# Hybrid layer of bidirectional gated linear attention and state-space scans

A Trainium2 kernel in Tile, and a series of changes to it. Each change is traced through the code, then its result is given.

The kernel works on nine blocks of 256 tokens in eight sections that alternate between a gated-linear-attention head ("g") and a state-space group ("s"). Section 0 normalises each block and stores it in `uD`; later sections reload it, split it into F32R high and low parts, and project it with `mm3`, which sums three matmul products per k step in a `pj` bank. Generators such as `gla_first`, `ssd_first_a`, `ssd_first_b` and `final` sit in `workers`, and each `tick()` after a projection group emits their code up to the next `yield`. Tiles share a fixed number of slots per tag, taken in the order in which the code first writes them, and the framework inserts the waits between engines and DMAs. `fmin` records how close the decays come to the floor, and `gla_exact` holds a form of the attention without that clamp.

## The inputs

The reference program's inputs, by name, type and shape:

~~~text
x_prompt: float32 [1, 2048, 1024]
x_sample: float32 [1, 256, 1024]
p_prompt: float32 [1, 1, 2048, 256]
p_sample: float32 [1, 1, 256, 256]
norm_g: float32 [1, 1024]
w_in: float32 [1, 1024, 6208]
w_gla_gate: float32 [1, 2, 16, 512]
b_gla_gate: float32 [1, 2, 512]
gla_onorm_g: float32 [1, 256]
conv_w: float32 [1, 5, 2048]
conv_b: float32 [1, 2048]
dt_bias: float32 [1, 2, 16]
a_log: float32 [1, 2, 16]
d_skip: float32 [1, 16]
ssd_norm_g: float32 [1, 1024]
w_out: float32 [1, 2048, 1024]
w_ple_gate: float32 [1, 1024, 1024]
w_ple_proj: float32 [1, 256, 1024]
ple_norm_g: float32 [1, 1024]
final_norm_g: float32 [1024]
~~~

## The kernel

This version passes the check below. Parts that the changes do not touch are left out, as marked.

~~~python
import math
from contextlib import ExitStack
import concourse.bass as bass
import concourse.tile as tile
from concourse import mybir
from concourse._compat import with_exitstack
F32 = mybir.dt.float32
F32R = mybir.dt.float32r
AF = mybir.ActivationFunctionType
ALU = mybir.AluOpType
PSUM = bass.MemoryType.PSUM
DRAM = bass.MemoryType.DRAM
P = 128
T = 256
C = 128
NBP, NBS = 8, 1
NB = NBP + NBS
NT = NB * T
KT = 8
NH = 4
EPS = 1e-6
TAU = 16.0
QS = 128 ** -0.5
CLAMP = -40.0 * TAU
@with_exitstack
def hybrid(ctx, tc, xT, pT, wsec, wsmall, wlast, wproj, wgate, bgate, norm_g, gla_g,
# ... lines 27 to 29 left out
    const = ctx.enter_context(tc.tile_pool(name="const", bufs=1))
    dram = ctx.enter_context(tc.tile_pool(name="scratch", bufs=1, space=DRAM))
    wpool = ctx.enter_context(tc.tile_pool(name="wpool", bufs=1))
    upool = ctx.enter_context(tc.tile_pool(name="upool", bufs=1))
    pp = ctx.enter_context(tc.tile_pool(name="pp", bufs=1, space=PSUM))
    def bank(tag, shape, name):
        return pp.tile(shape, F32, name=name, tag=tag, bufs=3 if tag == "pj" else 5)
    uD = [dram.tile([P, KT, T], F32, name=f"uD{b}") for b in range(NB)]
    lrD = [dram.tile([96, T], F32, name=f"lrD{b}") for b in range(NB)]
    laD = [dram.tile([NH, P, 2, T], F32, name=f"laD{b}") for b in range(NB)]
    fbD = [dram.tile([32, T], F32, name=f"fbD{b}") for b in range(NB)]
    ebD = [dram.tile([32, T], F32, name=f"ebD{b}") for b in range(NB)]
    mixD = [dram.tile([8, P, 2, T], F32, name=f"mixD{b}") for b in range(NB)]
    ssD = [dram.tile([8, 1, T], F32, name=f"ssD{b}") for b in range(NB)]
    zD = [dram.tile([P, 2, T], F32, name=f"zD{b}") for b in range(NB)]
    UD = [[dram.tile([P, 2, T], F32, name=f"UD{b}_{q}") for q in range(2)] for b in range(NB)]
    SbD = [dram.tile([2, P, T], F32, name=f"SbD{b}") for b in range(NB)]
    hD = [dram.tile([P, KT, T], F32, name=f"hD{b}") for b in range(NB)]
    h1D = [dram.tile([P, KT, T], F32, name=f"h1D{b}") for b in range(NB)]
    ident = const.tile([P, P], F32, name="ident")
# ... lines 50 to 52 left out
    ones = const.tile([P, P], F32, name="ones")
    ve.memset(ones, 1.0)
    mask = const.tile([P, 2, C], F32, name="mask")
# ... lines 56 to 60 left out
    floor = const.tile([P, C], F32, name="floor")
    ve.memset(floor, CLAMP)
    zero = const.tile([P, C], F32, name="zero")
    ve.memset(zero, 0.0)
    fmin = const.tile([P, 2], F32, name="fmin")
    ve.memset(fmin, 0.0)
    eps = const.tile([P, 1], F32, name="eps")
    ve.memset(eps, EPS)
    eps4 = const.tile([P, 1], F32, name="eps4")
    ve.memset(eps4, 4.0 * EPS)
    def vec(name, src, shape, scale=None):
        t = const.tile(shape, F32, name=name)
# ... lines 73 to 87 left out
    aneg = const.tile([32, 1], F32, name="aneg")
    sc.activation(aneg, alog, AF.Exp)
    ve.tensor_scalar(aneg, aneg, -1.0, None, ALU.mult)
    dirm = const.tile([32, 2], F32, name="dirm")
# ... lines 92 to 96 left out
    tm = const.tile([P, 2 * NB, 96], F32, name="tm")
    def split(raw, hi, lo, hi_eng, lo_eng):
        copy(hi_eng, hi, raw)
        lo_eng.tensor_tensor(lo, raw, hi.bitcast(F32), ALU.subtract)
    def copy(eng, dst, src):
        if eng is sc:
            sc.activation(dst, src, AF.Copy)
        else:
            eng.tensor_copy(dst, src)
    def walloc(tag, shape, name, bufs, dt):
        return wpool.tile(shape, dt, name=name, tag=tag, bufs=bufs)
    def load_w(src, tag, alloc=None):
        halves = []
        for kh in range(2):
            raw = upool.tile([P, 4, T], F32, name=f"wr_{tag}_{kh}", tag="uraw", bufs=2)
            sy.dma_start(raw, src[kh])
            hi, lo = ((alloc or walloc)(f"w{q}", [P, 4, T], f"w{q}_{tag}_{kh}", 8, F32R) for q in ("h", "l"))
            split(raw, hi, lo, sc, ve)
            halves.append((hi, lo))
        return halves
    def new_u(name):
        return [tuple(upool.tile([P, 4, T], F32R, name=f"{name}_{q}{kh}", tag=f"u{q}", bufs=3)
                      for q in ("h", "l")) for kh in range(2)]
    def load_u(src, name, hi_eng):
        u = new_u(name)
        for kh in range(2):
            raw = upool.tile([P, 4, T], F32, name=f"{name}_r{kh}", tag="uraw", bufs=2)
            sy.dma_start(raw, src[:, 4 * kh:4 * kh + 4, :])
            split(raw, u[kh][0], u[kh][1], hi_eng, po)
        return u
    def mm3(outs, lhs, rhs, nk=KT):
        for k in range(nk):
            (lh, ll), (rh, rl) = lhs(k), rhs(k)
            te.matmul(outs, lhsT=lh, rhs=rh, start=(k == 0), stop=False, skip_group_check=True)
            te.matmul(outs, lhsT=lh, rhs=rl, start=False, stop=False, skip_group_check=True)
            te.matmul(outs, lhsT=ll, rhs=rh, start=False, stop=(k == nk - 1), skip_group_check=True)
    def wcols(w, f):
        return lambda k: tuple(t[:, k % 4, f * P:(f + 1) * P] for t in w[k // 4])
    def wfull(w):
        return lambda k: tuple(t[:, k % 4, :] for t in w[k // 4])
    def ucols(u, c=None):
        if c is None:
            return lambda k: tuple(t[:, k % 4, :] for t in u[k // 4])
        return lambda k: tuple(t[:, k % 4, c * C:(c + 1) * C] for t in u[k // 4])
    def proj_f(w, u, name):
        ps = bank("pj", [P, 2, T], name)
        for f in range(2):
            mm3(ps[:, f, :], wcols(w, f), ucols(u))
        return ps
    def proj_t(w, u, name):
        ps = bank("pj", [P, 2, T], name)
        for c in range(2):
            mm3(ps[:, c, :], ucols(u, c), wfull(w))
        return ps
    def rstd(ss, r, n, e):
        sc.activation(r, ss, AF.Sqrt, bias=e[:, 0:1], scale=1.0 / n)
        ve.reciprocal(r, r)
    def sum_k(sq, s, eng):
        eng.tensor_tensor(sq[:, 0:4, :], sq[:, 0:4, :], sq[:, 4:8, :], ALU.add)
        eng.tensor_tensor(sq[:, 0:2, :], sq[:, 0:2, :], sq[:, 2:4, :], ALU.add)
        eng.tensor_tensor(s, sq[:, 0, :], sq[:, 1, :], ALU.add)
    def mix_block(b, half, r, name):
        u = new_u(name)
        for kh in range(2):
            raw = upool.tile([P, 4, T], F32, name=f"{name}_r{kh}", tag="uraw", bufs=2)
            sy.dma_start(raw.rearrange("p (s f) t -> p s f t", s=2),
                         mixD[b][4 * half + 2 * kh:4 * half + 2 * kh + 2].rearrange("s p f t -> p s f t"))
            for k in range(4):
                kk = 4 * kh + k
                g = g_gla[:, kk % 2:kk % 2 + 1] if half == 0 else g_ssd[:, kk:kk + 1]
                rr = r[:, kk // 2, :] if half == 0 else r[:, 0, :]
                ve.scalar_tensor_tensor(raw[:, k, :], raw[:, k, :], g, rr, ALU.mult, ALU.mult)
            split(raw, u[kh][0], u[kh][1], sc, po)
        return u
    def seq_edges(b):
        return b in (0, NBP), b in (NBP - 1, NB - 1)
    with ExitStack() as mctx:
        mp = mctx.enter_context(tc.tile_pool(name="mix", bufs=1))
        bufs = {"t4k": 5, "t2k": 11, "t1k": 6, "y1": 10, "qd": 10, "ac": 10, "U": 2, "S": 3, "xr": 2, "xc": 2, "ad": 3,
                "wg": 1, "tot": 2}
        def tmp(tag, shape, name, dt=F32):
            return mp.tile(shape, dt, name=name, tag=tag, bufs=bufs[tag])
        wsm = []
        raw = tmp("t2k", [P, KT, 64], "wsm_raw")
        sy.dma_start(raw, wsmall)
        for q in ("h", "l"):
            wsm.append(tmp("t2k", [P, KT, 64], f"wsm_{q}", F32R))
        split(raw, wsm[0], wsm[1], ve, ve)
        def prep(b):
            nm = f"p{b}"
            xs, sums = [], []
            for kh in range(2):
                x = tmp("xr", [P, 4, T], f"{nm}x{kh}")
                sy.dma_start(x, xT[b][:, 4 * kh:4 * kh + 4, :])
                sq = tmp("t4k", [P, 4, T], f"{nm}sq{kh}")
                sc.activation(sq, x, AF.Square)
                s = tmp("t1k", [P, T], f"{nm}s{kh}")
                po.tensor_tensor(sq[:, 0:2, :], sq[:, 0:2, :], sq[:, 2:4, :], ALU.add)
                po.tensor_tensor(s, sq[:, 0, :], sq[:, 1, :], ALU.add)
                xs.append(x)
                sums.append(s)
            ps = bank("pm", [P, T], nm + "ps")
            for kh in range(2):
                te.matmul(ps, lhsT=ones, rhs=sums[kh], start=(kh == 0), stop=(kh == 1))
            r = tmp("t1k", [P, T], nm + "r")
            sc.activation(r, ps, AF.Ln, bias=eps[:, 0:1], scale=1.0 / 1024.0)
            sc.activation(r, r, AF.Exp, scale=-0.5)
            u = new_u(nm + "u")
            for kh in range(2):
                x = xs[kh]
                for k in range(4):
                    ve.scalar_tensor_tensor(x[:, k, :], x[:, k, :], g_in[:, 4 * kh + k:4 * kh + k + 1], r, ALU.mult,
                                            ALU.mult)
                sy.dma_start(uD[b][:, 4 * kh:4 * kh + 4, :], x)
                split(x, u[kh][0], u[kh][1], ve, po)
            return u
        def prep_small(b, u):
            nm = f"g{b}"
            ps = bank("pj", [64, T], nm + "ps")
            mm3(ps, lambda k: (wsm[0][:, k, :], wsm[1][:, k, :]), ucols(u))
            lr = tmp("t1k", [96, T], nm + "lr", F32R)
            sc.activation(lr[32:64], ps[32:64], AF.Copy)
            sc.activation(lr[64:96], ps[32:64], AF.Copy)
            ve.tensor_tensor(lr[0:32], ps[32:64], lr[32:64].bitcast(F32), ALU.subtract)
            sy.dma_start(lrD[b], lr.bitcast(F32))
            dts = tmp("t4k", [32, 4, T], nm + "dt")
            xd, ed, fw, tl = (dts[:, k, :] for k in range(4))
            ve.tensor_scalar(xd, ps[0:32], dtb[:, 0:1], None, ALU.add)
            sc.activation(ed, xd, AF.Abs)
            sc.activation(ed, ed, AF.Exp, scale=-1.0)
            sc.activation(ed, ed, AF.Ln, bias=1.0)
            ve.scalar_tensor_tensor(ed, xd, 0.0, ed, ALU.max, ALU.add)
            st = tmp("t1k", [96, T], nm + "st")
            po.tensor_copy(st[32:64], ed)
            ad = xd
            ve.tensor_scalar(ad, ed, aneg[:, 0:1], None, ALU.mult)
            for c in range(2):
                cs = slice(c * C, (c + 1) * C)
                ve.tensor_tensor_scan(fw[:, cs], ad[:, cs], zero[0:32], 0.0, ALU.add, ALU.add)
                rev = lambda t: bass.AP(t.tensor, t[:, c * C + C - 1:c * C + C].offset, [list(t.ap[0]), [-1, C]])
                ve.tensor_tensor_scan(rev(tl), rev(ad), zero[0:32], 0.0, ALU.add, ALU.add)
            ve.tensor_scalar(tl, tl, dirm[:, 1:2], None, ALU.mult)
            ve.scalar_tensor_tensor(st[0:32], fw, dirm[:, 0:1], tl, ALU.mult, ALU.add)
            sy.dma_start(fbD[b], st[0:32])
            for c in range(2):
                cs = slice(c * C, (c + 1) * C)
                sc.activation(tl[:, cs], st[0:32, cs], AF.Exp, scale=-1.0, bias=fw[:, c * C + C - 1:c * C + C])
            ve.tensor_tensor(st[64:96], tl, ed, ALU.mult)
            ex = fw
            sc.activation(ex, st[0:32], AF.Exp)
            sy.dma_start(ebD[b], ex)
            pt = bank("pm", [P, 2, 96], nm + "pt")
            for c in range(2):
                te.transpose(pt[:, c, :], st[:, c * C:(c + 1) * C], ident[0:96, 0:96])
            ve.tensor_copy(tm[:, 2 * b:2 * b + 2, :], pt)
        class Sec:
            def __init__(self, i):
                self.i, self.kind, self.h = i, "gs"[i % 2], i // 2
                self.d1 = i % 2
                self.y1, self.qd, self.ac = {}, {}, {}
                self.S = {0: None, 1: None}
                self.E, self.xr, self.xc, self.a, self.zz = {}, {}, {}, {}, {}
                self.y1done = set()
                self.finished = False
                self.ms = self.h if self.kind == "g" else NH + self.h
                self.order = list(range(NB)) if self.d1 == 0 else list(range(NB - 1, -1, -1))
        def chunks(d):
            return (0, 1) if d == 0 else (1, 0)
        def fresh(d, b, c):
            first, last = seq_edges(b)
            return (first and c == 0) if d == 0 else (last and c == 1)
        def storage(s, b):
            nm = f"s{s.i}b{b}"
            s.y1[b] = tmp("y1", [P, 2, 2, C], nm + "y1")
            s.qd[b] = tmp("qd", [P, T], nm + "qd")
            s.ac[b] = tmp("ac", [P, 2, 4], nm + "ac")
        def state_step(s, d, b, c, a, U, nm, eng):
            old = None if fresh(d, b, c) else s.S[d]
            S = tmp("S", [P, T], nm)
# ... lines 276 to 284 left out
        def chunk_sums(cm, la, bound, op):
            for c in range(2):
# ... lines 287 to 289 left out
                ve.tensor_tensor_scan(rev(cm), rev(la), bound, 0.0, ALU.add, op)
        def gate_weights(h):
            raw = tmp("t1k", [96, 2, P], f"wgr{h}")
            po.memset(raw, 0.0)
            for q in range(3):
                for d in range(2):
                    sy.dma_start(raw[32 * q + 16 * d:32 * q + 16 * d + 16, d, :], wgate[d][:, h * P:(h + 1) * P])
            wg = tmp("wg", [96, 2, P], f"wg{h}", F32R)
            ve.tensor_copy(wg, raw)
            ve.tensor_tensor(wg[64:96], raw[64:96], wg[64:96].bitcast(F32), ALU.subtract)
            return wg
        def gla_decay(s, b, wg):
            nm = f"s{s.i}b{b}d"
            lr = tmp("t1k", [96, T], nm + "lr", F32R)
            sy.dma_start(lr.bitcast(F32), lrD[b])
            pg = bank("pm", [P, 2, T], nm + "pg")
            e = tmp("t2k", [P, 2, T], nm + "e")
            m = tmp("t2k", [P, 2, T], nm + "m")
            for d in range(2):
                bias = bg[:, d, s.h:s.h + 1]
                te.matmul(pg[:, d, :], lhsT=wg[:, d, :], rhs=lr, start=True, stop=True)
                sc.activation(e[:, d, :], pg[:, d, :], AF.Abs, bias=bias)
                ve.tensor_scalar(m[:, d, :], pg[:, d, :], bias, 0.0, ALU.add, ALU.min)
            sc.activation(e, e, AF.Exp, scale=-1.0)
            sc.activation(e, e, AF.Ln, bias=1.0)
            po.tensor_tensor(m, m, e, ALU.subtract)
            sy.dma_start(laD[b][s.h], m)
            cm = e
            chunk_sums(cm, m, floor, ALU.max)
            ve.tensor_tensor(fmin, fmin, cm[:, 0, C - 1::C], ALU.min)
            ve.tensor_tensor(fmin, fmin, cm[:, 1, 0::C], ALU.min)
            E = tmp("t2k", [P, 2, T], nm + "E")
            sc.activation(E, cm, AF.Exp, scale=1.0 / TAU)
            sc.activation(m, cm, AF.Exp, scale=-1.0 / TAU)
            s.E[b] = (E, m)
# ... lines 325 to 344 left out
        def gla_first(s):
            d1, d2 = s.d1, 1 - s.d1
            for b in s.order:
                while b not in s.a:
                    yield
                nm = f"s{s.i}b{b}f"
                v = s.a[b]
                qt, q1, kt, kh = s.E.pop(b)
                pa = bank("pm", [P, 2, 2, C], nm + "pa")
                for c in range(2):
                    for d in range(2):
                        cs = slice(c * C, (c + 1) * C)
                        te.matmul(pa[:, c, d, :], lhsT=kt[:, d, cs], rhs=qt[d][:, cs], start=True, stop=True,
                                  skip_group_check=True)
                am = tmp("t2k", [P, 2, 2, C], nm + "am")
                ve.tensor_tensor(am, pa, mask.unsqueeze(1).to_broadcast([P, 2, 2, C]), ALU.mult)
                att = tmp("t1k", [P, 2, C], nm + "att")
                po.tensor_tensor(att, am[:, :, 0, :], am[:, :, 1, :], ALU.add)
                pt = bank("pm", [P, 2, 2, C], nm + "pt")
                for d in range(2):
                    for c in range(2):
                        te.transpose(pt[:, d, c, :], kh[:, d, c * C:(c + 1) * C], ident)
                kT = tmp("t2k", [P, 2, 2, C], nm + "kT")
                sc.activation(kT, pt, AF.Copy)
                yield
                py = bank("pm", [P, 2, 2, C], nm + "py")
                U = tmp("U", [P, 2, T], nm + "U")
                for c in chunks(d1):
                    cs = slice(c * C, (c + 1) * C)
                    pu = bank("pm", [P, 2, T], f"{nm}pu{c}")
                    for d in (d1, d2):
                        te.matmul(pu[:, d, :], lhsT=kT[:, d, c, :], rhs=v[:, c, :], start=True, stop=True,
                                  skip_group_check=True)
                    inter = not fresh(d1, b, c)
                    for f in range(2):
                        te.matmul(py[:, c, f, :], lhsT=v[:, c, f * P:(f + 1) * P], rhs=att[:, c, :], start=True,
                                  stop=not inter, skip_group_check=True)
                        if inter:
                            te.matmul(py[:, c, f, :], lhsT=s.S[d1][:, f * P:(f + 1) * P], rhs=q1[:, cs], start=False,
                                      stop=True, skip_group_check=True)
                    state_step(s, d1, b, c, s.ac[b][:, c, 1:2], pu[:, d1, :], f"{nm}S{c}", ve)
                    sc.activation(U[:, c, :], pu[:, d2, :], AF.Copy)
                    if c == chunks(d1)[1]:
                        sc.activation(s.y1[b], py, AF.Copy)
                        sy.dma_start(UD[b][s.i % 2], U)
                        s.y1done.add(b)
                    yield
        def ssd_raw(s, b, j, ps):
            if j == 0:
                s.xr[b] = tmp("xr", [P, 4, T + 4], f"xr{s.i}_{b}")
            xr = s.xr[b]
            sc.activation(xr[:, 2 * j:2 * j + 2, 2:T + 2], ps, AF.Copy)
            if j == 0:
                return
            first, last = seq_edges(b)
            if first:
                po.memset(xr[:, :, 0:2], 0.0)
            if last:
                po.memset(xr[:, :, T + 2:T + 4], 0.0)
            else:
                po.tensor_copy(xr[:, :, T + 2:T + 4], s.xr[b + 1][:, :, 2:4])
                po.tensor_copy(s.xr[b + 1][:, :, 0:2], xr[:, :, T:T + 2])
                ssd_conv(s, b + 1)
            if first:
                ssd_conv(s, b)
        def ssd_conv(s, b):
            nm = f"s{s.i}b{b}c"
            xr, g = s.xr[b], s.h
            storage(s, b)
            cc = tmp("t4k", [P, 4, T], nm + "cc")
            for f in range(4):
                t = 2 * g + f if f < 2 else 8 + 4 * (f - 2) + g
                sc.activation(cc[:, f, :], xr[:, f, 0:T], AF.Identity, scale=cw[:, t, 0:1], bias=cb[:, t:t + 1])
                for k in range(1, 5):
                    ve.scalar_tensor_tensor(cc[:, f, :], xr[:, f, k:k + T], cw[:, t, k:k + 1], cc[:, f, :],
                                            ALU.mult, ALU.add)
            th = tmp("t4k", [P, 4, T], nm + "th")
            sc.activation(th, cc, AF.Tanh)
            xc = tmp("xc", [P, 3, T], nm + "xc")
            ve.scalar_tensor_tensor(xc, th[:, 0:3, :], 1.0, cc[:, 0:3, :], ALU.add, ALU.mult)
            ve.scalar_tensor_tensor(s.qd[b], th[:, 3, :], 1.0, cc[:, 3, :], ALU.add, ALU.mult)
            y1 = s.y1[b].rearrange("p c f i -> p f c i")
            for f in range(2):
                ve.tensor_scalar(y1[:, f], xc[:, f, :].rearrange("p (c i) -> p c i", c=2),
                                 dsk[:, 2 * g + f:2 * g + f + 1], None, ALU.mult)
            s.xc[b] = xc
        def ebc(d, g, b, nm):
            t = tmp("t2k", [P, 2, T], nm)
            src = ebD[b]
            for hh in range(2):
                sy.dma_start(t[64 * hh:64 * hh + 64],
                             bass.AP(src.tensor, src.offset + (16 * d + 4 * g + hh) * T, [[0, 64], [2 * T, 2], [1, T]]))
            return t
        def ssd_first_a(s):
            g = s.h
            for b in s.order:
                while b not in s.xc:
                    yield
                nm = f"s{s.i}b{b}f"
                xc = s.xc[b]
                Bf, Cf = xc[:, 2, :], s.qd[b]
                pcb = bank("pm", [P, 2, C], nm + "pcb")
                pxt = bank("pm", [P, 2, 2, C], nm + "pxt")
# ... lines 448 to 456 left out
                cbm = tmp("t2k", [P, 2, 2, C], nm + "cbm")
                ve.tensor_tensor(cbm, pcb.unsqueeze(2).to_broadcast([P, 2, 2, C]),
                                 mask.unsqueeze(1).to_broadcast([P, 2, 2, C]), ALU.mult)
                xt = tmp("t2k", [P, 2, T], nm + "xt")
                sc.activation(xt, pxt.rearrange("p c f e -> p c (f e)"), AF.Copy)
                xh = []
                for d in range(2):
                    t = tmp("t2k", [P, 2, T], f"{nm}xh{d}")
                    w = tm[:, 2 * b:2 * b + 2, 64 + 16 * d + 4 * g:64 + 16 * d + 4 * g + 4]
                    ve.tensor_tensor(t.rearrange("p c (r e) -> p c r e", e=64),
                                     pxt.rearrange("p c f (r e) -> p c (f r) e", e=64),
                                     w.unsqueeze(3).to_broadcast([P, 2, 4, 64]), ALU.mult)
                    xh.append(t)
                bt = tmp("t1k", [P, 2, C], nm + "bt")
                sc.activation(bt, pbt, AF.Copy)
                src = fbD[b]
                ad = tmp("ad", [P, 2, 2, 4], nm + "ad")
                Gs = {}
                for c in chunks(s.d1):
                    fb = tmp("t4k", [P, 2, 4, C], f"{nm}fb{c}")
                    for d in range(2):
                        sy.dma_start(fb[:, d], bass.AP(src.tensor, src.offset + (16 * d + 4 * g) * T + c * C,
                                                       [[0, P], [T, 4], [1, C]]))
                    sc.activation(ad[:, 0, c, :], fb[:, 0, :, C - 1], AF.Exp)
                    sc.activation(ad[:, 1, c, :], fb[:, 1, :, 0], AF.Exp)
                    ch = 2 * b + c
                    col = lambda k, d, r: tm[:, ch, 32 * k + 16 * d + 4 * g + r:32 * k + 16 * d + 4 * g + r + 1]
                    sg = tmp("t2k", [P, 4, C], f"{nm}sg{c}")
                    for r in range(4):
                        ve.tensor_scalar(sg[:, r, :], fb[:, 0, r, :], col(0, 0, r), None, ALU.subtract)
                        ve.scalar_tensor_tensor(sg[:, r, :], fb[:, 1, r, :], col(0, 1, r), sg[:, r, :], ALU.subtract,
                                                ALU.min)
                    sc.activation(sg, sg, AF.Exp)
                    G = tmp("t2k", [P, 4, C], f"{nm}G{c}")
                    for r in range(4):
                        sc.activation(G[:, r, :], cbm[:, c, 1, :], AF.Copy, scale=col(1, 1, r))
                        ve.scalar_tensor_tensor(G[:, r, :], cbm[:, c, 0, :], col(1, 0, r), G[:, r, :], ALU.mult, ALU.add)
                    po.tensor_tensor(G, G, sg, ALU.mult)
                    Gs[c] = G
                ve.tensor_copy(s.ac[b], ad[:, 1 - s.d1])
                s.a[b] = (xt, xh, bt, Gs, ad)
                yield
                yield
                yield
        def ssd_first_b(s):
            d1, d2, g = s.d1, 1 - s.d1, s.h
            for b in s.order:
                while b not in s.a:
                    yield
                yield
                nm = f"s{s.i}b{b}g"
                xt, xh, bt, Gs, ad = s.a.pop(b)
                Cf = s.qd[b]
                py = bank("pm", [P, 2, 2, C], nm + "py")
                pi = None
                if not all(fresh(d1, b, c) for c in range(2)):
                    pi = bank("pm", [P, 2, 2, C], nm + "pi")
                    e1 = ebc(d1, g, b, nm + "e1")
                U = tmp("U", [P, 2, T], nm + "U")
                for c in chunks(d1):
                    cs = slice(c * C, (c + 1) * C)
                    pu = bank("pm", [P, 2, T], f"{nm}pu{c}")
                    for d in (d1, d2):
                        te.matmul(pu[:, d, :], lhsT=bt[:, c, :], rhs=xh[d][:, c, :], start=True, stop=True,
                                  skip_group_check=True)
                    for r in range(4):
                        te.matmul(py[64 * (r % 2):64 * (r % 2) + 64, c, r // 2, :], lhsT=xt[:, c, 64 * r:64 * r + 64],
                                  rhs=Gs[c][:, r, :], start=True, stop=True, skip_group_check=True)
                    if not fresh(d1, b, c):
                        for f in range(2):
                            te.matmul(pi[:, c, f, :], lhsT=s.S[d1][:, f * P:(f + 1) * P], rhs=Cf[:, cs], start=True,
                                      stop=True, skip_group_check=True)
                    state_step(s, d1, b, c, ad[:, d1, c, :], pu[:, d1, :], f"{nm}S{c}", ve)
                    sc.activation(U[:, c, :], pu[:, d2, :], AF.Copy)
                    if c == chunks(d1)[0]:
                        yield
                sy.dma_start(UD[b][s.i % 2], U)
                y1 = s.y1[b]
                for c in range(2):
                    if not fresh(d1, b, c):
                        t = tmp("t1k", [P, 2, C], f"{nm}t{c}")
                        ve.tensor_tensor(t, pi[:, c], e1.rearrange("p f (c i) -> p c f i", c=2)[:, c], ALU.mult)
                        po.tensor_tensor(y1[:, c], y1[:, c], t, ALU.add)
                ve.tensor_tensor(y1, py, y1, ALU.add)
                s.y1done.add(b)
                yield
        def final(s):
            d2 = 1 - s.d1
            for b in reversed(s.order):
# ... lines 546 to 548 left out
                U = tmp("U", [P, 2, T], nm + "U")
# ... lines 550 to 575 left out
            s.finished = True
        def emit(nm, kind, b, ms, o, zz):
            w = tmp("t2k", [P, 2, T], nm + "w")
            po.tensor_tensor(w, o, zz, ALU.mult)
            sy.dma_start(mixD[b][ms], w)
            sq = tmp("t2k", [P, 2, T], nm + "sq")
            sc.activation(sq, o if kind == "g" else w, AF.Square)
            po.tensor_tensor(sq[:, 0, :], sq[:, 0, :], sq[:, 1, :], ALU.add)
            def late():
                ps = bank("pm", [P, T], nm + "ps")
                te.matmul(ps, lhsT=ones, rhs=sq[:, 0, :], start=True, stop=True)
                row = tmp("t1k", [1, T], nm + "row")
                sc.activation(row, ps[0:1, :], AF.Copy)
                sy.dma_start(ssD[b][ms], row)
            return late
# ... lines 591 to 597 left out
        def tick():
            for x in list(later):
                x[0] -= 1
                if x[0] <= 0:
                    later.remove(x)
                    x[1]()
            for w in list(workers):
                if next(w, "end") == "end":
                    workers.remove(w)
        prev = None
        pairs = {}
        need = lambda i: [(3 * i - 1, "z")] * (i > 0) + [(23, "y")] * (i == 7) + [(3 * i, "a"), (3 * i + 1, "b")]
        def get_w(n):
            if n not in pairs:
                pairs[n] = load_w(wsec[n], f"n{n}")
            return pairs[n]
        for i in range(8):
            s = Sec(i)
            hi_eng = ve if s.kind == "g" else sc
            if s.kind == "g":
                wg = gate_weights(s.h)
            if i == 0:
                sc.preload_act_table_set("natural_log_exp_and_others")
                u = prep(s.order[0])
            for n, _ in need(i):
                get_w(n)
            if prev is not None:
                workers.append(final(prev))
            workers.append(gla_first(s) if s.kind == "g" else ssd_first_a(s))
            if s.kind == "s":
                workers.append(ssd_first_b(s))
            nxt = None
            for n, b in enumerate(s.order):
                if n == 0 and i > 0:
                    u = u_next
                after = s.order[n + 1] if n + 1 < NB else None
                if i == 0:
                    prep_small(b, u)
                    gla_decay(s, b, wg)
                    tick()
                elif n == 0 and s.kind == "g":
                    gla_decay(s, b, wg)
                u_next = None
                for g, (wn, what) in enumerate(need(i)):
                    if what in "zy":
                        ps = proj_f(get_w(wn), u, f"p{what}{i}_{b}")
                        zz = gate_z(ps, f"{what}{i}_{b}")
                        if what == "z":
                            prev.zz[b] = zz
                        else:
                            sy.dma_start(zD[b], zz)
                    elif s.kind == "g" and what == "a":
                        gla_qk(s, b, proj_f(get_w(wn), u, f"pq{i}_{b}"))
                    elif s.kind == "g":
                        pv = proj_t(get_w(wn), u, f"pv{i}_{b}")
                        v = tmp("t2k", [P, 2, T], f"v{i}_{b}")
                        sc.activation(v, pv, AF.Copy)
                        s.a[b] = v
                    else:
                        ssd_raw(s, b, 0 if what == "a" else 1, proj_f(get_w(wn), u, f"px{what}{i}_{b}"))
                    if g == 0:
                        if after is not None:
                            if i == 0:
                                u_next = prep(after)
                            else:
                                u_next = load_u(uD[after], f"u{i}_{after}", hi_eng)
                            if s.kind == "g" and i > 0:
                                gla_decay(s, after, wg)
                        elif i < 7:
                            nb = (Sec(i + 1).order)[0]
                            u_next = load_u(uD[nb], f"u{i + 1}_{nb}", hi_eng)
                    if n == NB - 1 and i < 7:
                        todo = [m for m, _ in need(i + 1) if m not in pairs]
                        for m in todo[:1]:
                            get_w(m)
                    tick()
                if n == NB // 2 and i < 6:
                    get_w(need(i + 1)[0][0])
                u = u_next
            prev2, prev = prev, s
        def exact_att(nm, att, q, k, cm, cs, lv):
            pa = bank("pm", [P, C], nm + "pd")
            te.matmul(pa, lhsT=k[:, cs], rhs=q[:, cs], start=True, stop=True)
            ve.tensor_tensor(att, pa, ident, ALU.mult)
            B = C // 2
            for l in range(7):
                n = C // (2 * B)
                ex = tmp("t1k", [P, 2, C], f"{nm}ex{l}")
                qe, ke = (ex[:, j].rearrange("p (n h b) -> p n h b", h=2, b=B) for j in range(2))
                cf, cb_ = (cm[:, d, cs].rearrange("p (n h b) -> p n h b", h=2, b=B) for d in range(2))
                rf = cf[:, :, 0, B - 1:B].to_broadcast([P, n, B])
                rb = cb_[:, :, 1, 0:1].to_broadcast([P, n, B])
                ve.tensor_tensor(qe[:, :, 1, :], cf[:, :, 1, :], rf, ALU.subtract)
                ve.tensor_tensor(qe[:, :, 0, :], cb_[:, :, 0, :], rb, ALU.subtract)
                ve.tensor_tensor(ke[:, :, 0, :], rf, cf[:, :, 0, :], ALU.subtract)
                ve.tensor_tensor(ke[:, :, 1, :], rb, cb_[:, :, 1, :], ALU.subtract)
                sc.activation(ex, ex, AF.Exp, scale=1.0 / TAU)
                ve.tensor_tensor(ex[:, 0], ex[:, 0], q[:, cs], ALU.mult)
                ve.tensor_tensor(ex[:, 1], ex[:, 1], k[:, cs], ALU.mult)
                pa = bank("pm", [P, C], f"{nm}pa{l}")
                te.matmul(pa, lhsT=ex[:, 1], rhs=ex[:, 0], start=True, stop=True)
                am = tmp("t1k", [P, C], f"{nm}am{l}")
                ve.tensor_tensor(am, pa, lv[:, l, :], ALU.mult)
                ve.tensor_tensor(att, att, am, ALU.add)
                B //= 2
        def gla_exact(h):
            nm = "x"
            w = {}
            for n, key in enumerate(("qk", "v", "z")):
                w[key] = []
                for kh in range(2):
                    t = (tmp("t4k", [P, 4, T], f"{nm}w{key}{kh}") if n < 2 else
                         upool.tile([P, 4, T], F32, name=f"{nm}w{key}{kh}", tag="uh", bufs=3))
                    sy.dma_start(t, wsec[6 * h + n, kh])
                    w[key].append(t)
            lv = tmp("t4k", [P, 7, C], nm + "lv")
            sy.dma_start(lv, levels)
            def load(b, tag):
                u = [upool.tile([P, 4, T], F32, name=f"{nm}{tag}{b}{kh}", tag="ul", bufs=3) for kh in range(2)]
                for kh in range(2):
                    sy.dma_start(u[kh], uD[b][:, 4 * kh:4 * kh + 4, :])
                return u
            def px_f(dst, key, f, u):
                for k in range(KT):
                    te.matmul(dst, lhsT=w[key][k // 4][:, k % 4, f * P:(f + 1) * P], rhs=u[k // 4][:, k % 4, :],
                              start=(k == 0), stop=(k == KT - 1), skip_group_check=True)
            def kv(b, u, tag):
                ps = bank("pj", [P, 2, T], f"{nm}{tag}pk{b}")
# ... lines 726 to 741 left out
            def update(b, c, d, cm, k, v, S, tag):
                n = f"{nm}{tag}{b}{c}"
                e = c * C + (C - 1) * (1 - d)
                tot = tmp("tot", [P, 2], n + "tot")
                ve.tensor_scalar(tot[:, 0:1], cm[:, d, e:e + 1], 1.0 / TAU, None, ALU.mult)
                sc.activation(tot[:, 1:2], tot[:, 0:1], AF.Exp)
                kh = tmp("t1k", [P, C], n + "kh")
                sc.activation(kh, cm[:, d, c * C:(c + 1) * C], AF.Exp, scale=-1.0 / TAU, bias=tot[:, 0:1])
                ve.tensor_tensor(kh, kh, k[:, c * C:(c + 1) * C], ALU.mult)
                pt = bank("pm", [P, C], n + "pt")
                te.transpose(pt, kh, ident)
                kT = tmp("t1k", [P, C], n + "kT")
                sc.activation(kT, pt, AF.Copy)
                pu = bank("pm", [P, T], n + "pu")
                te.matmul(pu, lhsT=kT, rhs=v[:, c, :], start=True, stop=True)
                S2 = tmp("S", [P, T], n + "S")
                ve.scalar_tensor_tensor(S2, S, tot[:, 1:2], pu, ALU.mult, ALU.add)
                return S2
            def state0(n):
                S = tmp("S", [P, T], n)
                ve.memset(S, 0.0)
                return S
            for b in range(NB - 1, -1, -1):
# ... lines 765 to 769 left out
                for c in (1, 0):
                    if fresh(1, b, c):
                        S = state0(f"{nm}aS0{b}")
                    sy.dma_start(SbD[b][c], S)
                    S = update(b, c, 1, cm, k, v, S, "a")
            for b in range(NB):
# ... lines 776 to 791 left out
                for c in range(2):
                    cs = slice(c * C, (c + 1) * C)
                    if fresh(0, b, c):
                        S = state0(f"{nm}bS0{b}")
                    Sb = tmp("U", [P, T], f"{nm}Sb{b}{c}")
                    sy.dma_start(Sb, SbD[b][c])
                    att = tmp("t1k", [P, C], f"{nm}att{b}{c}")
                    exact_att(f"{nm}{b}{c}", att, q, k, cm, cs, lv)
                    py = bank("pm", [P, 2, C], f"{nm}py{b}{c}")
                    for f in range(2):
                        fs = slice(f * P, (f + 1) * P)
                        te.matmul(py[:, f, :], lhsT=v[:, c, fs], rhs=att, start=True, stop=False, skip_group_check=True)
                        te.matmul(py[:, f, :], lhsT=S[:, fs], rhs=qt[:, 0, cs], start=False, stop=False,
                                  skip_group_check=True)
                        te.matmul(py[:, f, :], lhsT=Sb[:, fs], rhs=qt[:, 1, cs], start=False, stop=True,
                                  skip_group_check=True)
                    sc.activation(o[:, :, cs], py, AF.Copy)
                    S = update(b, c, 0, cm, k, v, S, "b")
                emit(f"{nm}e{b}", "g", b, h, o, zz)()
        while workers or later:
            tick()
        ind = const.tile([P, 2], F32, name="ind")
        ve.tensor_scalar(ind, fmin, 0.999 * CLAMP, None, ALU.is_le)
        pn = bank("pm", [1, 2], "pn")
        te.matmul(pn, lhsT=ones[:, 0:1], rhs=ind, start=True, stop=True)
        cnt = const.tile([1, 2], F32, name="cnt")
        ve.tensor_copy(cnt, pn)
        ve.tensor_tensor(cnt[:, 0:1], cnt[:, 0:1], cnt[:, 1:2], ALU.add)
        flag = const.tile([1, 1], mybir.dt.int32, name="flag")
# ... lines 821 to 850 left out
    with ExitStack() as lctx:
        lp = lctx.enter_context(tc.tile_pool(name="last", bufs=1))
        def tmp(tag, shape, name, bufs, dt=F32):
            return lp.tile(shape, dt, name=name, tag=tag, bufs=bufs)
# ... lines 855 to 877 left out
    with ExitStack() as lctx:
        lp = lctx.enter_context(tc.tile_pool(name="last2", bufs=1))
# ... lines 880 to 886 left out
        def embed(b):
            nm = f"l{b}"
            pr = tmp("t2k", [P, 2, T], nm + "pr", 4)
            sy.dma_start(pr, pT[b])
            ph = tmp("ph", [P, 2, T], nm + "ph", 2, F32R)
            pl = tmp("pl", [P, 2, T], nm + "pl", 2, F32R)
            split(pr, ph, pl, ve, ve)
            h = tmp("h8k", [P, KT, T], nm + "h", 2)
            sy.dma_start(h, hD[b])
            uh = new_u(nm + "hh")
            for kh in range(2):
                split(h[:, 4 * kh:4 * kh + 4, :], uh[kh][0], uh[kh][1], ve, po)
            e = tmp("e8k", [P, KT, T], nm + "e", 2)
            acc = tmp("t2k", [P, 2, T], nm + "acc", 4)
            for n in range(4):
                ps = bank("pm", [P, 2, T], f"{nm}pe{n}")
                for f in range(2):
                    cs = slice(n * T + f * P, n * T + f * P + P)
                    mm3(ps[:, f, :], lambda k: (wp[0][:, k, cs], wp[1][:, k, cs]),
                        lambda k: (ph[:, k, :], pl[:, k, :]), 2)
                sc.activation(e[:, 2 * n:2 * n + 2, :], ps, AF.Copy)
                sq = acc if n == 0 else tmp("t2k", [P, 2, T], f"{nm}sq{n}", 4)
                sc.activation(sq, ps, AF.Square)
                if n:
                    po.tensor_tensor(acc, acc, sq, ALU.add)
            return h, uh, e, acc
        def embed_norm(b, acc):
            nm = f"l{b}"
            pe = bank("pm", [P, T], nm + "pe")
            for f in range(2):
                te.matmul(pe, lhsT=ones, rhs=acc[:, f, :], start=(f == 0), stop=(f == 1))
            re = tmp("t1k", [P, T], nm + "re", 4)
            rstd(pe, re, 1024.0, eps)
            return re
# ... lines 921 to 962 left out
    def feat_major(m):
        return np.ascontiguousarray(m.reshape(NB, T, -1, P).transpose(0, 3, 2, 1))
    def cols(w):
        k, m = w.shape
        return w.reshape(k // 512, 4, P, m // T, T).transpose(3, 0, 2, 1, 4)
    def pervec(v):
        return np.ascontiguousarray(v.reshape(-1, P).T)
# ... lines 970 to 1001 left out
def _build(shapes):
    import concourse.bacc as _bacc
    nc = _bacc.Bacc("TRN2", target_bir_lowering=False, num_devices=1)
    args = [nc.dram_tensor(n, s, F32, kind="ExternalInput").ap() for n, s in shapes.items()]
    args.append(nc.dram_tensor("out", (NB, P, KT, T), F32, kind="ExternalOutput").ap())
# ... lines 1007 to 1018 left out
~~~

## The check

Each version is built for the chip and then run in the instruction-level simulator with its race detector on. The run must end, and the outputs must be finite and agree with the reference within bounds. A version can fail by a data race (a PSUM bank conflict among them), a semaphore race, a deadlock, NaN or inf, wrong values, a read of memory that it has not written, or a refusal by the build. The simulator fills memory that was never written with NaN and refuses most reads of bytes that still belong to an earlier tile. Tile gives a tile its slot at its first write; tiles of one tag take their slots in the order in which the code first writes them, while other ready work may be reordered; a deadlock over slots is found when the kernel is built.

## Change 1, to the kernel above

This one passes the check and is taken as given; a later change starts from it.

~~~diff
--- before.py
+++ after.py
@@ -626,10 +626,7 @@
             workers.append(gla_first(s) if s.kind == "g" else ssd_first_a(s))
             if s.kind == "s":
                 workers.append(ssd_first_b(s))
-            nxt = None
             for n, b in enumerate(s.order):
-                if n == 0 and i > 0:
-                    u = u_next
                 after = s.order[n + 1] if n + 1 < NB else None
                 if i == 0:
                     prep_small(b, u)
~~~

## Change 2, on top of change 1

~~~diff
--- before.py
+++ after.py
@@ -124,12 +124,16 @@
             sy.dma_start(raw, src[:, 4 * kh:4 * kh + 4, :])
             split(raw, u[kh][0], u[kh][1], hi_eng, po)
         return u
-    def mm3(outs, lhs, rhs, nk=KT):
-        for k in range(nk):
+    def mm3(outs, lhs, rhs, ks=range(KT), start=True, stop=True):
+        for k in ks:
             (lh, ll), (rh, rl) = lhs(k), rhs(k)
-            te.matmul(outs, lhsT=lh, rhs=rh, start=(k == 0), stop=False, skip_group_check=True)
+            te.matmul(outs, lhsT=lh, rhs=rh, start=start and k == ks[0], stop=False, skip_group_check=True)
             te.matmul(outs, lhsT=lh, rhs=rl, start=False, stop=False, skip_group_check=True)
-            te.matmul(outs, lhsT=ll, rhs=rh, start=False, stop=(k == nk - 1), skip_group_check=True)
+            te.matmul(outs, lhsT=ll, rhs=rh, start=False, stop=stop and k == ks[-1], skip_group_check=True)
+    def mm3_bank(ps, lhs, rhs):
+        for kh in range(2):
+            for f in range(2):
+                mm3(ps[:, f, :], lhs(f), rhs(f), range(4 * kh, 4 * kh + 4), kh == 0 and f == 0, kh == 1)
     def wcols(w, f):
         return lambda k: tuple(t[:, k % 4, f * P:(f + 1) * P] for t in w[k // 4])
     def wfull(w):
@@ -140,13 +144,11 @@
         return lambda k: tuple(t[:, k % 4, c * C:(c + 1) * C] for t in u[k // 4])
     def proj_f(w, u, name):
         ps = bank("pj", [P, 2, T], name)
-        for f in range(2):
-            mm3(ps[:, f, :], wcols(w, f), ucols(u))
+        mm3_bank(ps, lambda f: wcols(w, f), lambda f: ucols(u))
         return ps
     def proj_t(w, u, name):
         ps = bank("pj", [P, 2, T], name)
-        for c in range(2):
-            mm3(ps[:, c, :], ucols(u, c), wfull(w))
+        mm3_bank(ps, lambda c: ucols(u, c), lambda c: wfull(w))
         return ps
     def rstd(ss, r, n, e):
         sc.activation(r, ss, AF.Sqrt, bias=e[:, 0:1], scale=1.0 / n)
@@ -611,12 +613,11 @@
             if n not in pairs:
                 pairs[n] = load_w(wsec[n], f"n{n}")
             return pairs[n]
-        for i in range(8):
-            s = Sec(i)
+        secs = [Sec(i) for i in range(8)]
+        for i, s in enumerate(secs):
             hi_eng = ve if s.kind == "g" else sc
-            if s.kind == "g":
+            if i == 0:
                 wg = gate_weights(s.h)
-            if i == 0:
                 sc.preload_act_table_set("natural_log_exp_and_others")
                 u = prep(s.order[0])
             for n, _ in need(i):
@@ -632,8 +633,6 @@
                     prep_small(b, u)
                     gla_decay(s, b, wg)
                     tick()
-                elif n == 0 and s.kind == "g":
-                    gla_decay(s, b, wg)
                 u_next = None
                 for g, (wn, what) in enumerate(need(i)):
                     if what in "zy":
@@ -661,8 +660,10 @@
                             if s.kind == "g" and i > 0:
                                 gla_decay(s, after, wg)
                         elif i < 7:
-                            nb = (Sec(i + 1).order)[0]
+                            nb = secs[i + 1].order[0]
                             u_next = load_u(uD[nb], f"u{i + 1}_{nb}", hi_eng)
+                            if s.kind == "s":
+                                gla_decay(secs[i + 1], nb, wg)
                     if n == NB - 1 and i < 7:
                         todo = [m for m, _ in need(i + 1) if m not in pairs]
                         for m in todo[:1]:
@@ -670,8 +671,10 @@
                     tick()
                 if n == NB // 2 and i < 6:
                     get_w(need(i + 1)[0][0])
+                    if s.kind == "s":
+                        wg = gate_weights(secs[i + 1].h)
                 u = u_next
-            prev2, prev = prev, s
+            prev = s
         def exact_att(nm, att, q, k, cm, cs, lv):
             pa = bank("pm", [P, C], nm + "pd")
             te.matmul(pa, lhsT=k[:, cs], rhs=q[:, cs], start=True, stop=True)
@@ -900,7 +903,7 @@
                 for f in range(2):
                     cs = slice(n * T + f * P, n * T + f * P + P)
                     mm3(ps[:, f, :], lambda k: (wp[0][:, k, cs], wp[1][:, k, cs]),
-                        lambda k: (ph[:, k, :], pl[:, k, :]), 2)
+                        lambda k: (ph[:, k, :], pl[:, k, :]), range(2))
                 sc.activation(e[:, 2 * n:2 * n + 2, :], ps, AF.Copy)
                 sq = acc if n == 0 else tmp("t2k", [P, 2, T], f"{nm}sq{n}", 4)
                 sc.activation(sq, ps, AF.Square)
~~~

The change interleaves the two halves of a projection bank by k-half under one `start`, and moves a GLA section's `gate_weights` and first `gla_decay` into the section before it. Two things are to be checked: whether the first matmul into `ps[:, 1, :]` overwrites rather than adds to old contents, and whether the single `wg` slot and the storage tiles are free at the earlier calls.

`ps` is `[P, 2, T]` in F32, 2 × 256 × 4 bytes, so it fills one 2 KiB bank. `mm3_bank` visits (kh, f) as (0,0), (0,1), (1,0), (1,1), and only the first matmul of (0,0) has `start`. The Trainium skill's page "PSUM — Partial Sum Buffer" states that this flag clears the written-bits of the whole bank over the quadrants written, here all 128 partitions. Accesses to one bank of a tensor keep code order. The first matmul into `ps[:, 1, :]` therefore finds clear bits and overwrites, and the two kh = 1 calls find set bits and add.

`gate_weights` for sections 2, 4 and 6 now runs at `n` = 4 of sections 1, 3 and 5. Every matmul that reads the old `wg` was emitted by the end of the GLA section before and needs nothing of the new tile, so the slot frees. The moved `gla_decay` comes at `n` = 8, after that load. It allocates `lr`, `e`, `m` and `E` but no `y1`, `qd` or `ac`, and `secs` keeps `s.E[nb]` in the object that section `i + 1` uses. `E` and `m` hold two of the eleven `t2k` slots three ticks longer, beside at most seven of an `ssd_first_a` block.

Verdict: it passes the check.

Result: the version passed the check.

## Change 3, on top of change 2

~~~diff
--- before.py
+++ after.py
@@ -148,7 +148,8 @@
         return ps
     def proj_t(w, u, name):
         ps = bank("pj", [P, 2, T], name)
-        mm3_bank(ps, lambda c: ucols(u, c), lambda c: wfull(w))
+        for c in range(2):
+            mm3(ps[:, c, :], ucols(u, c), wfull(w))
         return ps
     def rstd(ss, r, n, e):
         sc.activation(r, ss, AF.Sqrt, bias=e[:, 0:1], scale=1.0 / n)
~~~

The change returns `proj_t` to one complete `mm3` chain per chunk `c`, each with its own `start`, while `proj_f` keeps `mm3_bank`. Two things are to be checked: whether the finished sums in `ps[:, 0, :]` survive the `start` of the chain into `ps[:, 1, :]` of the same bank, and whether the defaults of `mm3` give each chain all `KT` steps with one start and one stop.

`ps` is one 2 KiB bank, with `ps[:, 0, :]` in its first 256 F32 columns and `ps[:, 1, :]` in the other 256. The `start` of the second chain clears the written-bits of the whole bank, those of the first chain's columns included. The Trainium skill's page "PSUM — Partial Sum Buffer" states that only bits are cleared and the data stays readable. A cleared bit matters only to a later matmul on that column. The loop finishes `c` = 0 before `c` = 1, accesses to one bank keep code order, and no later matmul addresses `ps[:, 0, :]`. `sc.activation(v, pv, AF.Copy)` then reads both finished halves.

Each call passes three arguments, so `ks` is `range(KT)`, 0 to 7, with `start` and `stop` true. `start and k == ks[0]` holds for the first matmul of k = 0 alone, and `stop and k == ks[-1]` for the last of k = 7. A chain is 24 matmuls: the first overwrites whatever the slot held, and the other 23 find its bits set and add.

Verdict: it passes the check.

Result: the version passed the check.

## Change 4, on top of change 2

~~~diff
--- before.py
+++ after.py
@@ -257,7 +257,7 @@
                 self.d1 = i % 2
                 self.y1, self.qd, self.ac = {}, {}, {}
                 self.S = {0: None, 1: None}
-                self.E, self.xr, self.xc, self.a, self.zz = {}, {}, {}, {}, {}
+                self.E, self.xr, self.xs, self.xc, self.a, self.zz = {}, {}, {}, {}, {}, {}
                 self.y1done = set()
                 self.finished = False
                 self.ms = self.h if self.kind == "g" else NH + self.h
@@ -394,42 +394,52 @@
         def ssd_raw(s, b, j, ps):
             if j == 0:
                 s.xr[b] = tmp("xr", [P, 4, T + 4], f"xr{s.i}_{b}")
-            xr = s.xr[b]
-            sc.activation(xr[:, 2 * j:2 * j + 2, 2:T + 2], ps, AF.Copy)
-            if j == 0:
-                return
+            xr, js = s.xr[b], slice(2 * j, 2 * j + 2)
+            sc.activation(xr[:, js, 2:T + 2], ps, AF.Copy)
             first, last = seq_edges(b)
             if first:
-                po.memset(xr[:, :, 0:2], 0.0)
+                po.memset(xr[:, js, 0:2], 0.0)
             if last:
-                po.memset(xr[:, :, T + 2:T + 4], 0.0)
+                po.memset(xr[:, js, T + 2:T + 4], 0.0)
             else:
-                po.tensor_copy(xr[:, :, T + 2:T + 4], s.xr[b + 1][:, :, 2:4])
-                po.tensor_copy(s.xr[b + 1][:, :, 0:2], xr[:, :, T:T + 2])
-                ssd_conv(s, b + 1)
+                ve.tensor_copy(xr[:, js, T + 2:T + 4], s.xr[b + 1][:, js, 2:4])
+                ve.tensor_copy(s.xr[b + 1][:, js, 0:2], xr[:, js, T:T + 2])
+                ssd_conv(s, b + 1, j)
             if first:
-                ssd_conv(s, b)
-        def ssd_conv(s, b):
-            nm = f"s{s.i}b{b}c"
+                ssd_conv(s, b, j)
+        def ssd_conv(s, b, j):
+            nm = f"s{s.i}b{b}c{j}"
             xr, g = s.xr[b], s.h
-            storage(s, b)
-            cc = tmp("t4k", [P, 4, T], nm + "cc")
-            for f in range(4):
-                t = 2 * g + f if f < 2 else 8 + 4 * (f - 2) + g
-                sc.activation(cc[:, f, :], xr[:, f, 0:T], AF.Identity, scale=cw[:, t, 0:1], bias=cb[:, t:t + 1])
-                for k in range(1, 5):
-                    ve.scalar_tensor_tensor(cc[:, f, :], xr[:, f, k:k + T], cw[:, t, k:k + 1], cc[:, f, :],
+            if j == 0:
+                storage(s, b)
+            cc = tmp("t2k", [P, 2, T], nm + "cc")
+            c4 = tmp("t2k", [P, 2, T], nm + "c4")
+            tiles = (2 * g, 2 * g + 1) if j == 0 else (8 + g, 12 + g)
+            for f, t in enumerate(tiles):
+                x = xr[:, 2 * j + f]
+                sc.activation(cc[:, f, :], x[:, 0:T], AF.Identity, scale=cw[:, t, 0:1], bias=cb[:, t:t + 1])
+                sc.activation(c4[:, f, :], x[:, 4:T + 4], AF.Copy, scale=cw[:, t, 4:5])
+            for f, t in enumerate(tiles):
+                for k in range(1, 4):
+                    ve.scalar_tensor_tensor(cc[:, f, :], xr[:, 2 * j + f, k:k + T], cw[:, t, k:k + 1], cc[:, f, :],
                                             ALU.mult, ALU.add)
-            th = tmp("t4k", [P, 4, T], nm + "th")
+            po.tensor_tensor(cc, cc, c4, ALU.add)
+            th = c4
             sc.activation(th, cc, AF.Tanh)
-            xc = tmp("xc", [P, 3, T], nm + "xc")
-            ve.scalar_tensor_tensor(xc, th[:, 0:3, :], 1.0, cc[:, 0:3, :], ALU.add, ALU.mult)
-            ve.scalar_tensor_tensor(s.qd[b], th[:, 3, :], 1.0, cc[:, 3, :], ALU.add, ALU.mult)
-            y1 = s.y1[b].rearrange("p c f i -> p f c i")
-            for f in range(2):
-                ve.tensor_scalar(y1[:, f], xc[:, f, :].rearrange("p (c i) -> p c i", c=2),
-                                 dsk[:, 2 * g + f:2 * g + f + 1], None, ALU.mult)
-            s.xc[b] = xc
+            def gate():
+                if j == 0:
+                    xc = s.xs[b] = tmp("xc", [P, 3, T], nm + "xc")
+                    ve.scalar_tensor_tensor(xc[:, 0:2], th, 1.0, cc, ALU.add, ALU.mult)
+                    y1 = s.y1[b].rearrange("p c f i -> p f c i")
+                    for f in range(2):
+                        ve.tensor_scalar(y1[:, f], xc[:, f, :].rearrange("p (c i) -> p c i", c=2),
+                                         dsk[:, 2 * g + f:2 * g + f + 1], None, ALU.mult)
+                else:
+                    xc = s.xs[b]
+                    ve.scalar_tensor_tensor(xc[:, 2, :], th[:, 0, :], 1.0, cc[:, 0, :], ALU.add, ALU.mult)
+                    ve.scalar_tensor_tensor(s.qd[b], th[:, 1, :], 1.0, cc[:, 1, :], ALU.add, ALU.mult)
+                    s.xc[b] = xc
+            later.append([1, gate])
         def ebc(d, g, b, nm):
             t = tmp("t2k", [P, 2, T], nm)
             src = ebD[b]
@@ -471,6 +481,7 @@
                     xh.append(t)
                 bt = tmp("t1k", [P, 2, C], nm + "bt")
                 sc.activation(bt, pbt, AF.Copy)
+                yield
                 src = fbD[b]
                 ad = tmp("ad", [P, 2, 2, 4], nm + "ad")
                 Gs = {}
@@ -484,8 +495,9 @@
                     ch = 2 * b + c
                     col = lambda k, d, r: tm[:, ch, 32 * k + 16 * d + 4 * g + r:32 * k + 16 * d + 4 * g + r + 1]
                     sg = tmp("t2k", [P, 4, C], f"{nm}sg{c}")
+                    cum = tm[:, ch, 4 * g:4 * g + 4].unsqueeze(2).to_broadcast([P, 4, C])
+                    po.tensor_tensor(sg, fb[:, 0], cum, ALU.subtract)
                     for r in range(4):
-                        ve.tensor_scalar(sg[:, r, :], fb[:, 0, r, :], col(0, 0, r), None, ALU.subtract)
                         ve.scalar_tensor_tensor(sg[:, r, :], fb[:, 1, r, :], col(0, 1, r), sg[:, r, :], ALU.subtract,
                                                 ALU.min)
                     sc.activation(sg, sg, AF.Exp)
@@ -495,10 +507,10 @@
                         ve.scalar_tensor_tensor(G[:, r, :], cbm[:, c, 0, :], col(1, 0, r), G[:, r, :], ALU.mult, ALU.add)
                     po.tensor_tensor(G, G, sg, ALU.mult)
                     Gs[c] = G
+                    if c == chunks(s.d1)[0]:
+                        yield
                 ve.tensor_copy(s.ac[b], ad[:, 1 - s.d1])
                 s.a[b] = (xt, xh, bt, Gs, ad)
-                yield
-                yield
                 yield
         def ssd_first_b(s):
             d1, d2, g = s.d1, 1 - s.d1, s.h
~~~

The change runs the SSD convolution per half `j` on `t2k` tiles, defers its gating through `later`, and redistributes the yields and subtractions of `ssd_first_a`. Two things are to be checked: whether the edge columns of `xr[:, js]` are written before `ssd_conv` reads them for that half, and whether 11 `t2k` slots hold `cc` and `c4` until `gate` beside the tiles of the other workers.

Each `ssd_raw` call fills edges for its own `js`: memsets at sequence ends, otherwise the two `ve.tensor_copy` lines, which fill the right edge of `b` and the left edge of `b + 1` just before `ssd_conv(s, b + 1, j)`. The edge columns are written before they are read. `gate` is appended with count 1, so the next `tick` runs it ahead of the workers, and `cc` and `c4` are not held longer.

The break lies in the new yields. `ssd_first_a` now spends three ticks on a block and writes `s.ac[b]` in the third. In section 1 block 1 starts on the last tick, so block 0 takes section 2's third to fifth ticks. `gla_qk` of section 2's block 1 precedes that fifth tick; as `gla_decay` and `gla_first` write no `ac`, it is the writer there.

When block 0's copy comes, the ten `ac` slots hold section 1's blocks 8 to 1 and section 2's blocks 0 and 1. The first eight wait for `final`, whose `reversed(s.order)` starts at block 0 and needs this very tile. The other two wait for section 2's `final`, which starts at block 8, whose `ac` stands behind this one. The circle is closed.

Verdict: it deadlocks.

Result: the version deadlocked.

~~~text
DeadlockException: Deadlock detected!
Tile s1b0ac_5479 (needed by I-6241, InstTensorCopy from kernel.py::512) is waiting for a slot of tag 'ac' of pool 'mix' (bufs=10); all of that tag's slots are held by s1b1ac_5462, s1b2ac_5086, s1b3ac_4747, s1b4ac_4408, s1b5ac_4046, s1b6ac_3713, s1b7ac_3437, s1b8ac_2899, s2b0ac_5862, s2b1ac_6205.
Tile s3b7ffb0_9347 (needed by I-9348, InstDMACopy from kernel.py::491) is waiting for a slot of tag 't4k' of pool 'mix' (bufs=5); all of that tag's slots are held by s1b0ffb0_6219, s1b0ffb1_6101, s3b7ffb1_9235, s3b8ffb0_8794, s3b8ffb1_8709.
[cut]
~~~
